# A change to a kernel

A Trainium2 kernel in Tile. Each change is traced through the code before it is run; then its result is given, and at the end why.

## The inputs

From the reference program:

~~~python
D_MODEL = 2048
BATCH = 1
SEQ = 512
DEPTH = 1
DEC_BATCH = 8
DEC_SEQ = 4
PAST_LEN = 2048
PAGE_SIZE = 128
N_META = 16
WINDOW = 128
BLOCK = 128
A_HEADS = 16
A_KV_HEADS = 4
A_GROUP = A_HEADS // A_KV_HEADS
A_HEAD_DIM = 64
A_ROT_DIM = A_HEAD_DIM // 4
A_ROPE_THETA = 500000.0
A_WIDTH = A_HEADS * A_HEAD_DIM
A_KV_WIDTH = A_KV_HEADS * A_HEAD_DIM
R_HEADS = 8
R_KEY_DIM = 128
R_VAL_DIM = 256
R_QK_WIDTH = R_HEADS * R_KEY_DIM
R_V_WIDTH = R_HEADS * R_VAL_DIM
R_ROPE_THETA = 10000.0
R_CHUNK = 128
EPS = 1e-6
GN_EPS = 1e-5
NEG_INF = -1e30
SPLITS = (A_WIDTH, A_KV_WIDTH, A_KV_WIDTH, A_WIDTH, R_QK_WIDTH, R_QK_WIDTH, R_V_WIDTH, R_V_WIDTH, D_MODEL, D_MODEL)
SPLIT_POINTS = tuple(int(s) for s in np.cumsum(SPLITS)[:-1])
IN_WIDTH = sum(SPLITS)
kernel_name = "hybrid_swa_sink_retention_meta_step"
_first_inputs = setup_inputs
_narrow_inputs = setup_inputs
~~~

The reference program's inputs, by name, type and shape:

~~~text
x_prompt: float32 [1, 512, 2048]
x_sample: float32 [8, 4, 2048]
cache_win_k: float32 [1, 8, 128, 4, 64]
cache_win_v: float32 [1, 8, 128, 4, 64]
state_ret: float32 [1, 8, 8, 128, 256]
meta_tokens: float32 [16, 2048]
norm_gain: float32 [1, 2048]
w_in: float32 [1, 2048, 12800]
q_norm_gain: float32 [1, 64]
k_norm_gain: float32 [1, 64]
attn_sinks: float32 [1, 16]
ret_gn_gain: float32 [1, 2048]
ret_gn_bias: float32 [1, 2048]
w_branch_attn: float32 [1, 1024, 2048]
w_branch_ret: float32 [1, 2048, 2048]
w_out: float32 [1, 2048, 2048]
~~~

## The kernel

This version passes the check below. Parts that the changes do not touch are left out, as marked.

~~~python
from contextlib import ExitStack
import numpy as np
import concourse.bass as bass
import concourse.tile as tile
from concourse import mybir
from concourse._compat import with_exitstack
F32 = mybir.dt.float32
F32R = mybir.dt.float32r
AF = mybir.ActivationFunctionType
ALU = mybir.AluOpType
AX = mybir.AxisListType
P = 128
D = 2048
NK = 16
SEQ = 512
NS = 32
NM = 16
TF = 560
TC = 544
NEG = -1e30
RH = 8
LG = np.log(1.0 - np.exp(np.linspace(np.log(1.0 / 32), np.log(1.0 / 512), RH))).astype(np.float32)
C_QA, C_KA, C_VA, C_ZA = 0, 1024, 1280, 1536
C_QR, C_KR, C_VR, C_ZR, C_GA, C_GR = 2560, 3584, 4608, 6656, 8704, 10752
def rope_angles(pos, rot, theta):
    half = rot // 2
    arg = np.float32(-np.log(theta) * 2.0) * np.arange(half, dtype=np.float32) / np.float32(rot)
    inv = np.exp(arg.astype(np.float64))
    ang = pos.astype(np.float32)[:, None] * inv.astype(np.float32)[None, :]
    a = ang.astype(np.float64)
    return np.cos(a).astype(np.float32), np.sin(a).astype(np.float32)
def shape_tables():
    f = np.float32
    t = {}
    t["c_ident"] = np.eye(P, dtype=f)
    pos = np.concatenate([16 + np.arange(SEQ), 2048 + np.tile(np.arange(4), 8), np.arange(NM)])
# ... lines 37 to 51 left out
    for b in range(8):
        for g in range(4):
            for r in range(32):
                row = 32 * g + r
                tt = r % 4
                if r >= 16:
                    sm[b, row] = 0
                    continue
                sm[b, row, :128] = np.where(np.arange(128) > tt, 0, NEG)
                sm[b, row, 128 + 4 * b:128 + 4 * b + tt + 1] = 0
# ... lines 62 to 76 left out
    for b in range(8):
        for t1 in range(4):
            for t2 in range(t1 + 1):
                col = 32 * (b % 4) + 4 * (b // 4) + t1
                for r in range(3):
                    sd[:, 32 * r + 4 * b + t2, col] = np.exp((t1 - t2) * lg) * ks
    t["c_sdec"] = sd.astype(f)
    wk = np.zeros((P, 2, RH), np.float64)
    wk[:, 0] = np.exp((127.0 - np.arange(P))[:, None] * lg[None]) * ks
    wk[:96, 1] = np.exp((3.0 - np.arange(96) % 4)[:, None] * lg[None]) * ks
    wk[96:112, 1] = np.exp((15.0 - np.arange(16))[:, None] * lg[None]) * ks
    mb = ((np.arange(P)[:, None] % 32) // 4 == np.arange(8)[None, :]) & (np.arange(P) < 96)[:, None]
    t["c_small"] = np.concatenate([wk.reshape(P, 16), mb], 1).astype(f)
    return t
TABLES = shape_tables()
@with_exitstack
def hybrid_step(ctx: ExitStack, tc: tile.TileContext, A, O):
    nc = tc.nc
    NSLOT = 45
    W_AHEAD = 3
    NACT = 3
    LAG = 2
    D2, D3, D4, DQ = 3, 5, 4, 7
    ctx.enter_context(tc.manual_schedule())
    const = ctx.enter_context(tc.tile_pool(name="const", bufs=1))
    slotp = ctx.enter_context(tc.tile_pool(name="slotp", bufs=NSLOT))
    spl = ctx.enter_context(tc.tile_pool(name="spl", bufs=4))
    k4 = ctx.enter_context(tc.tile_pool(name="k4", bufs=6))
    sm = ctx.enter_context(tc.tile_pool(name="sm", bufs=3))
    dram = ctx.enter_context(tc.tile_pool(name="dram", bufs=1, space=bass.MemoryType.DRAM))
    st_setup, st_att, st_ret = ExitStack(), ExitStack(), ExitStack()
    pmain = ctx.enter_context(tc.tile_pool(name="pmain", bufs=2, space=bass.MemoryType.PSUM))
    psetup = st_setup.enter_context(tc.tile_pool(name="psetup", bufs=4, space=bass.MemoryType.PSUM))
    att = st_att.enter_context(tc.tile_pool(name="att", bufs=1))
    pools = {}
    def slot(dt=F32, name="slot"):
        return slotp.tile([P, TF], dt, tag="slot", name=name)
    def t4(dt=F32, name="t4"):
        return k4.tile([P, 1024], dt, tag="k4", name=name)
    def psb(name="psb"):
        return pools["side"].tile([P, 512], F32, tag="ps", name=name)
    def psmain(name="pm"):
        return pmain.tile([P, 2, 512], F32, tag="pm", name=name)
    def cst(shape, name, src=None, dt=F32):
        t = const.tile(shape, dt, name=name)
        if src is not None:
            nc.sync.dma_start(t, src)
        return t
    def tr(out, in_, n=P):
        nc.tensor.transpose(out, in_, ident[:n, :n])
    def split(hi, lo, src, eng=nc.vector):
        nc.scalar.activation(out=hi, in_=src, func=AF.Copy)
        eng.tensor_tensor(out=lo, in0=src, in1=hi.bitcast(F32), op=ALU.subtract)
    def r3(ap, n):
        return ap.rearrange("p (a n) -> p a n", n=n)
    a_scr = dram.tile([8, P, TC], F32, name="a_scr")
    m_scr = dram.tile([NK, P, TC], F32, name="m_scr")
    g_scr = dram.tile([NK, P, TC], F32, name="g_scr")
    r_scr = dram.tile([NK, P, TC], F32, name="r_scr")
    s_scr = dram.tile([NK, P, TC], F32, name="s_scr")
# ... lines 137 to 142 left out
    def load_x(i, cs=range(4)):
        for c in cs:
            t = slot(name="xin")
            nc.sync.dma_start(t[:, :512], xp[i][:, c * 512:c * 512 + 512])
            xparts[i].append(t[:, :512])
    ident = const.tile([P, P], F32, name="ident")
    gains_r = const.tile([48, P], F32, name="gains_r")
    def load_ext():
        xparts[4] = []
        for c in range(2):
            t = t4(name="xext")
            cs = slice(c * 1024, c * 1024 + 1024)
            nc.sync.dma_start(t[0:NS], A["x_sample"].rearrange("b t d -> (b t) d")[:, cs])
            nc.sync.dma_start(t[NS:48], A["meta_tokens"][:, cs])
            xparts[4] += [t[:48, :512], t[:48, 512:1024]]
    def rsqrt(out, in_, scale, eps, n):
        p = in_.shape[0]
        nc.vector.tensor_scalar(out=out, in0=in_, scalar1=scale, scalar2=eps, op0=ALU.mult, op1=ALU.add)
        nc.gpsimd.tensor_tensor(out=out, in0=out, in1=nhalf[:p, :n], op=ALU.pow)
    gains = cst([P, 48], "gains")
# ... lines 163 to 166 left out
    def sq(i, c):
        n = P if i < 4 else 48
        junk = att.tile([P, 512], F32, name="xjunk", bufs=2)
        x = xparts[i][c]
        if c % 2 == 0:
            nc.scalar.activation(out=junk[:n, :512], in_=x, func=AF.Square, accum_out=ss[:n, i, c:c + 1])
        else:
            nc.vector.scalar_tensor_tensor(out=junk[:n, :512], in0=x, scalar=1.0, in1=x, op0=ALU.mult,
                                           op1=ALU.mult, accum_out=ss[:n, i, c:c + 1])
    def rstd_side():
        dg = slot(name="diag")
        nc.vector.tensor_tensor(out=r3(dg[:, :512], P), in0=ident.unsqueeze(1).to_broadcast([P, 4, P]),
                                in1=xrs[:, 0:4].unsqueeze(2).to_broadcast([P, 4, P]), op=ALU.mult)
        nc.vector.tensor_scalar(out=dg[:48, 512:], in0=ident[:48, :48], scalar1=xrs[:48, 4:5], scalar2=None, op0=ALU.mult)
        yield 4
        pr = psb("prow"), psb("prowx")
        nc.tensor.matmul(pr[0], ones, dg[:, :512])
        nc.tensor.matmul(pr[1][:, :48], ones[:48], dg[:48, 512:])
        nc.scalar.activation(out=rrow[:, :512], in_=pr[0], func=AF.Copy)
        nc.scalar.activation(out=rrow[:, 512:], in_=pr[1][:, :48], func=AF.Copy)
    XH, XL = [], []
    def make_x(k, half):
# ... lines 189 to 191 left out
        px = psetup.tile([P, 512], F32, tag="px", name="px")
        c0, c1 = (0, 256) if half == 0 else (256, TF)
# ... lines 194 to 202 left out
    def start(j0, j1):
        load_x(0)
        nc.sync.dma_start(ident, A["c_ident"])
        for i, nm in enumerate(("norm_gain", "ret_gn_gain", "ret_gn_bias")):
            nc.sync.dma_start(gains_r[16 * i:16 * i + 16], A[nm].rearrange("o (k p) -> (o k) p", p=P))
        load_x(1, range(0, 2))
        run_load(j0, 0)
        load_x(1, range(2, 4))
        run_load(j0, 1)
        load_x(2)
        load_ext()
        load_x(3)
        run_load(j1, 0)
        run_load(j1, 1)
        for t, src in late_loads:
            nc.sync.dma_start(t, src)
        for c in range(4):
            sq(0, c)
        pg = psetup.tile([P, 512], F32, tag="px", name="pg")
        tr(pg[:, :48], gains_r, 48)
        nc.vector.tensor_copy(gains, pg[:, :48])
        for k in range(3):
            make_x(k, 0)
        run_split(j0, 0)
        plan = ({1: "10 11", 4: "12 13", 12: "20", 13: "21", 14: "22", 15: "23"},
                {1: "40 41", 3: "42 43", 6: "30", 8: "31", 10: "32", 12: "33"})
        j0.cuts = ((0, 256), (256, TF))
        for k in range(NK):
            if k + 3 < NK:
                make_x(k + 3, 0)
            for o in plan[0].get(k, "").split():
                sq(int(o[0]), int(o[1]))
            if k >= LAG:
                run_mm(j0, k - LAG, (0,))
            if k in (1, 5, 8):
                run_split(j0, {1: 1, 5: 2, 8: 3}[k])
        for k in range(3):
            make_x(k, 1)
            if k < LAG:
                run_mm(j0, k + NK - LAG, (0,))
        for k in range(NK):
            run_mm(j0, k, (1,))
            if k + 3 < NK:
                make_x(k + 3, 1)
            for o in plan[1].get(k, "").split():
                sq(int(o[0]), int(o[1]))
            if k % 4 == 3:
                run_split(j1, k // 4, nc.gpsimd)
        nc.vector.tensor_reduce(out=xrs, in_=ss, axis=AX.X, op=ALU.add)
        rsqrt(xrs, xrs, 1.0 / D, 1e-6, 5)
        st_setup.close()
        pools["side"] = ctx.enter_context(tc.tile_pool(name="pside", bufs=4, space=bass.MemoryType.PSUM))
        side_add(rstd_side(), 12)
        j0.evac(None)
    late_loads = []
    def lcst(shape, name, src, pool=const):
        t = pool.tile(shape, F32, name=name)
        late_loads.append((t, src))
        return t
    mask = lcst([P, 288], "mask", A["c_mask"], pool=att)
    arope = lcst([P, 2, 5, 1, 16], "arope", A["c_arope"].rearrange("p (s a o d) -> p s a o d", s=2, a=5, o=1), pool=att)
    small = lcst([P, 24], "small", A["c_small"])
    qkg = att.tile([P, 2, 1, 64], F32, name="qkg")
    late_loads.append((qkg[:, 0], A["q_norm_gain"].unsqueeze(0).to_broadcast([P, 1, 64])))
    late_loads.append((qkg[:, 1], A["k_norm_gain"].unsqueeze(0).to_broadcast([P, 1, 64])))
    sinkb = lcst([P, 16], "sinkb", A["attn_sinks"].to_broadcast([P, 16]))
    sinkr = att.tile([P, 1], F32, name="sinkr")
    sel = lcst([16, P], "sel", A["c_sel"], pool=att)
    sinkc = lcst([16, 1], "sinkc", A["attn_sinks"].rearrange("o h -> h o"), pool=att)
    class Job:
        def __init__(self, w, c0, nk, rhs, n, evac, pre=None, need=None, kdone=None):
            self.w, self.c0, self.nk, self.rhs, self.n, self.evac = w, c0, nk, rhs, n, evac
            self.pre, self.need, self.kdone, self.cuts = pre, need, kdone, None
            self.ps = None
            self.nsteps = nk // 4
    def run_load(job, hf):
        if hf == 0:
            job.raw, job.wsp = {}, {}
            if job.pre:
                job.pre()
        raw = t4(name="wraw")
        nk, n = (2, 512) if job in outs else (8, P)
        wv = job.w[hf * nk * P:(hf + 1) * nk * P, job.c0:job.c0 + n].rearrange("(k p) c -> p k c", p=P)
        nc.sync.dma_start(r3(raw, n), wv)
        job.raw[hf] = raw
    def run_split(job, s, eng=nc.vector):
        if job in outs:
            src = r3(job.raw[s // 2], 512)[:, s % 2]
            if s % 2:
                hi, lo = (late(F32R, "wspl")[:, :512] for _ in range(2))
            else:
                wt = spl.tile([P, 2, 512], F32R, tag="spl", name="wspl")
                hi, lo = wt[:, 0], wt[:, 1]
        else:
            src = r3(job.raw[s // 2], P)[:, 4 * (s % 2):4 * (s % 2) + 4]
            wt = spl.tile([P, 2, 4, P], F32R, tag="spl", name="wspl")
            hi, lo = wt[:, 0], wt[:, 1]
        split(hi, lo, src, eng)
        job.wsp[s] = hi, lo
        if s % 2 == 1 and job not in outs:
            job.raw.pop(s // 2)
    def run_mm(job, k, hs=(0, 1)):
        if k == 0 and not job.ps:
            job.ps = psmain("pproj")
        ps = job.ps
        cuts = job.cuts or ((0, job.n), (job.n, 2 * job.n))
        wh, wl = (w[:, k % 4] for w in job.wsp[k // 4])
        xh, xl = job.rhs(k)
        st, en = k == 0, k == job.nk - 1
        for w, x, a, e in ((wh, xh, st, False), (wh, xl, False, False), (wl, xh, False, en)):
            for h in hs:
                c0, c1 = cuts[h]
                nc.tensor.matmul(ps[:, h, :c1 - c0], w, x[:, c0:c1], start=a, stop=e)
    outs = []
    waiting, active = [], []
    clock = [0]
    def side_add(gen, delay=2):
        waiting.append([gen, clock[0] + delay])
    def side_step(nact=NACT, force=False):
        while waiting and len(active) < nact:
            active.append(waiting.pop(0))
        best = None
        for e in list(active):
            if e[1] <= clock[0] or force:
                if best is None or e[1] < best[1]:
                    best = e
                if not force:
                    break
        if best is None:
            return bool(active)
        try:
            d = next(best[0])
            best[1] = clock[0] + (d or 2)
        except StopIteration:
            active.remove(best)
        return True
    def side_drain(cond=lambda: False):
        while not cond() and (active or waiting):
            side_step(force=True)
    def run_jobs(jobs):
        steps = [(j, s) for j in jobs + outs for s in range(j.nsteps)]
        halves = [(j, h) for j in jobs + outs for h in range(j.nsteps // 2)]
        start(jobs[0], jobs[1])
        loaded, done_ = 4, 8
        for i, (j, s) in enumerate(steps):
            if i < 4:
                continue
            ahead = min(i + W_AHEAD, len(steps) - 1)
            while done_ <= ahead:
                while loaded < min(done_ // 2 + 3, len(halves)):
                    run_load(*halves[loaded])
                    loaded += 1
                run_split(*steps[done_])
                done_ += 1
            if j in outs:
                out_step(j, s)
                continue
            if s == 0 and j.need:
                side_drain(j.need)
            for k in range(4 * s, 4 * s + 4):
                run_mm(j, k)
                if j.kdone:
                    j.kdone(k)
                if k == j.nk - 1:
                    j.evac(r3ps(j))
                clock[0] += 1
                side_step()
    def r3ps(job):
        return job.ps[:, :, :job.n]
    def xr(k):
        return XH[k], XL[k]
    def evac_copy(ps, dst, n):
        nc.scalar.activation(out=r3(dst[:, :2 * n], n), in_=ps, func=AF.Copy)
    def evac_norm(ps, dst, n):
        nc.vector.tensor_tensor(out=r3(dst[:, :2 * n], n), in0=ps, in1=r3(rrow[:, :2 * n], n), op=ALU.mult)
    KH, KL = [None] * 4, [None] * 4
    done = {}
    rt = {}
    kxT = att.tile([P, 2, 48], F32, name="kxT")
    V4 = att.tile([P, 1024], F32, name="v4a")
    V4v = r3(V4, 256)
    vx = att.tile([48, 256], F32, name="vx")
    vz = att.tile([P, 4, 2, 64], F32, name="vz")
    nc.gpsimd.memset(vz, 0.0)
    vms = att.tile([P, 4, P], F32R, name="vms")
    qz = att.tile([P, 1024], F32, name="qz")
    qzv = qz.rearrange("p (b g c) -> p b g c", b=8, g=4)
    nc.gpsimd.memset(qz, 0.0)
    szs = att.tile([P, 8, 32], F32, name="szs")
    def to_tokens(raw, next_):
        kt = att.tile([P, 5, P], F32, tag="kt", name="kt", bufs=2)
        pa, pb = psb("pta"), psb("ptb")
        for i in range(4):
            tr(pa[:, i * P:i * P + P], raw[:, i * P:i * P + P])
        w = next_
        tr(pb[:w, :P], raw[:, SEQ:SEQ + w])
        nc.gpsimd.memset(kt[:, 4], 1.0)
        nc.vector.tensor_tensor(out=kt[:, 0:4], in0=r3(pa, P), in1=xrs[:, 0:4].unsqueeze(2).to_broadcast([P, 4, P]),
                                op=ALU.mult)
        nc.vector.tensor_scalar(out=kt[:w, 4], in0=pb[:w, :P], scalar1=xrs[:w, 4:5], scalar2=None, op0=ALU.mult)
        return kt
    def norm_rope(kt, which):
        kv = kt.rearrange("p a (h d) -> p (a h) d", d=64)
        k4d = kt.rearrange("p a (h d) -> p a h d", d=64)
        sq = att.tile([P, 10, 64], F32, tag="sq", name="sq", bufs=1)
        nc.scalar.activation(out=sq, in_=kv, func=AF.Square)
        rs = sm.tile([P, 10, 1], F32, name="rs")
        rs2 = rs.rearrange("p a o -> p (a o)")
        nc.vector.tensor_reduce(out=rs2, in_=sq, axis=AX.X, op=ALU.add)
        rsqrt(rs2, rs2, 1.0 / 64, 1e-6, 10)
        yield 6
        nc.vector.tensor_tensor(out=kv, in0=kv, in1=rs.to_broadcast([P, 10, 64]), op=ALU.mult)
        nc.vector.tensor_tensor(out=kv, in0=kv, in1=qkg[:, which].to_broadcast([P, 10, 64]), op=ALU.mult)
        t1 = att.tile([P, 5, 2, 16], F32, name="rt1")
        t2 = att.tile([P, 5, 2, 16], F32, name="rt2")
        cc = arope[:, 0].to_broadcast([P, 5, 2, 16])
        nc.vector.tensor_tensor(out=t1, in0=k4d[:, :, :, 0:16], in1=cc, op=ALU.mult)
        for a, b in ((0, 8), (8, 0)):
            s = arope[:, 1, :, :, a:a + 8].to_broadcast([P, 5, 2, 8])
            nc.vector.tensor_tensor(out=t2[:, :, :, a:a + 8], in0=k4d[:, :, :, b:b + 8], in1=s, op=ALU.mult)
        nc.vector.tensor_tensor(out=k4d[:, :, :, 0:16], in0=t1, in1=t2, op=ALU.add)
    def k_side(n, raw):
        kt = to_tokens(raw, 48)
        yield 3
        yield from norm_rope(kt, 1)
# ... lines 428 to 437 left out
        for j in range(2):
            kh, kl = (att.tile([P, TF], F32R, tag="kk", name=q, bufs=8) for q in ("kh", "kl"))
# ... lines 440 to 450 left out
        for b in range(8):
            nc.sync.dma_start(O["win_k_sample"][0, b, 124:128, 2 * n:2 * n + 2, :],
                         kt[4 * b:4 * b + 4, 4].rearrange("p (h d) -> p h d", d=64))
    def v_side(n, raw):
        pa, pb = psb("pva"), psb("pvb")
        for i in range(4):
# ... lines 457 to 475 left out
    def pair_side(i, raw, get_sz):
# ... lines 477 to 485 left out
        Q = []
# ... lines 487 to 502 left out
    def block_side(i, blk, Q, st, get_sz):
        g = i // 2
        nkeys = 272 if blk else 144
        c0 = 144 * (blk - 1) if blk else 0
# ... lines 507 to 510 left out
        mx = sm.tile([P, 2], F32, name="mx")
        sums = sm.tile([P, 2], F32, name="sums")
# ... lines 513 to 521 left out
        nmx = sm.tile([P, 2], F32, name="nmx")
        es = sm.tile([P, 2], F32, name="es")
# ... lines 524 to 535 left out
        pc = sm.tile([P, 4, 2, NM], F32, tag="s512", name="pc", bufs=9)
# ... lines 537 to 543 left out
        PT = slot(name="PT")
# ... lines 545 to 553 left out
        for src, rh in ((V4v[:, max(blk - 1, 0), gs], 0), (V4v[:, blk, gs], P)):
# ... lines 555 to 577 left out
    def sample_load(b2):
        t, m = att.tile([P, 1024], F32, name="kvc", bufs=2), slot(name="smk")
        tv = t.rearrange("p (s b d) -> p s b d", s=2, b=2)
        for q, nm in enumerate(("k", "v")):
            nc.sync.dma_start(tv[:, q], A["cache_win_" + nm][0, 2 * b2:2 * b2 + 2].rearrange("b p h d -> p b (h d)"))
        mv = r3(m[:, :352], 176)
        nc.sync.dma_start(mv, A["c_smask"][2 * b2:2 * b2 + 2].rearrange("b p n -> p b n"))
        return tv[:, 0], tv[:, 1], mv
    smp = []
    def sample_side():
# ... lines 588 to 593 left out
        for b in range(8):
# ... lines 595 to 611 left out
            mx = sm.tile([P, 1], F32, name="smx")
            sums = sm.tile([P, 1], F32, name="ssum")
            nmx = sm.tile([P, 1], F32, name="snmx")
            es = sm.tile([P, 1], F32, name="ses")
# ... lines 616 to 628 left out
            PT = slot(name="sPT")
# ... lines 630 to 648 left out
        oas = att.tile([P, 8, 8, 4], F32, tag="oas", name="oas", bufs=1)
# ... lines 650 to 665 left out
        pools["ret"] = st_ret.enter_context(tc.tile_pool(name="ret", bufs=1))
        for i in range(2):
            rt["qp", i] = pools["ret"].tile([P, 4, 32], F32, name=f"qpad{i}")
            rt["qd", i] = pools["ret"].tile([P, 2, 4, 32], F32, name=f"qpd{i}")
            nc.gpsimd.memset(rt["qp", i], 0.0)
            nc.gpsimd.memset(rt["qd", i], 0.0)
        for i in range(3):
            rt["rep", i] = pools["ret"].tile([P, P], F32, name=f"rep{i}")
            nc.gpsimd.memset(rt["rep", i], 0.0)
        done["ret"] = True
    def copy_windows():
        for nm in ("k", "v"):
            nc.sync.dma_start(O[f"win_{nm}_sample"][0, :, 0:124], A[f"cache_win_{nm}"][0, :, 4:128])
    w_in = A["w_in"][0]
    def job_raw(c0, n, after):
        def ev(ps):
            t = slot(name="raw")
            if job.cuts:
                for h, (a, b) in enumerate(job.cuts):
                    nc.scalar.activation(out=t[:, a:b], in_=job.ps[:, h, :b - a], func=AF.Copy)
            else:
                evac_copy(ps, t, n)
            side_add(after(t), 3)
        job = Job(w_in, c0, NK, xr, n, ev)
        return job
    szt = {}
    def job_silu(c0, store):
        def ev(ps):
            t = slot(name="sz")
            evac_norm(ps, t, 272)
            nc.scalar.activation(out=t[:, :TC], in_=t[:, :TC], func=AF.Silu)
            store(t)
        return Job(w_in, c0, NK, xr, 272, ev)
    def job_gate(c0, scr, alloc=slot):
        def ev(ps):
            t = alloc(name="sg")
            evac_norm(ps, t, 272)
            nc.scalar.activation(out=t[:, :TC], in_=t[:, :TC], func=AF.Sigmoid)
            nc.sync.dma_start(scr, t[:, :TC])
        return Job(w_in, c0, NK, xr, 272, ev)
    jobs = []
    for n in range(2):
        jobs.append(job_raw(C_KA + n * P, 280, lambda t, n=n: k_side(n, t)))
    for n in range(2):
        jobs.append(job_raw(C_VA + n * P, 280, lambda t, n=n: v_side(n, t)))
    def mark(fn):
        jobs[-1].evac = (lambda e: (lambda ps: (e(ps), fn())))(jobs[-1].evac)
    for i in range(8):
# ... lines 714 to 719 left out
    def load_rope():
        rt["c"], rt["s"] = slot(name="rcos"), slot(name="rsin")
        nc.sync.dma_start(rt["c"][:, :TF], A["c_rcos"])
        nc.sync.dma_start(rt["s"][:, :TF], A["c_rsin"])
        for q in "cs":
            nc.gpsimd.tensor_tensor(out=rt[q][:, :TF], in0=rt[q][:, :TF], in1=rrow, op=ALU.mult)
    mark(load_rope)
    def job_rope(c0, n, store):
        def ev(ps):
            o, t = slot(name="rot"), slot(name="rtmp")
            c, s = r3(rt["c"][:, :2 * n], n), r3(rt["s"][:, :2 * n], n)
            ov, tv = r3(o[:, :2 * n], n), r3(t[:, :2 * n], n)
            nc.vector.tensor_tensor(out=ov, in0=ps, in1=c, op=ALU.mult)
            nc.vector.tensor_tensor(out=tv[0:64], in0=ps[64:128], in1=s[64:128], op=ALU.mult)
            nc.vector.tensor_tensor(out=tv[64:128], in0=ps[0:64], in1=s[0:64], op=ALU.mult)
            nc.gpsimd.tensor_tensor(out=o[:, :2 * n], in0=o[:, :2 * n], in1=t[:, :2 * n], op=ALU.add)
            store(o)
        return Job(w_in, c0, NK, xr, n, ev)
    def ret_side(h, R):
# ... lines 739 to 743 left out
        def r512(dt=F32, name="r512"):
            return rp_.tile([P, P], dt, tag="r512", name=name, bufs=7)
        def r1k(dt=F32, name="r1k"):
            return rp_.tile([P, 256], dt, tag="r1k", name=name, bufs=15)
        def r2k(dt=F32, name="r2k"):
            return rp_.tile([P, 512], dt, tag="r2k", name=name, bufs=7)
# ... lines 750 to 760 left out
        for t, src in zip(reps, (kT, R["v"][0], R["v"][1])):
# ... lines 762 to 801 left out
        kwm = rp_.tile([P, 1024], F32R, name="kwm")
# ... lines 803 to 805 left out
        Vh, Vl = t4(F32R, "rvh"), rp_.tile([P, 1024], F32R, name="rvl", bufs=1)
# ... lines 807 to 832 left out
        def split_state(c):
            Sh[c], Sl[c] = r1k(F32R, "Sh"), r1k(F32R, "Sl")
            split(Sh[c], Sl[c], S[c])
# ... lines 836 to 841 left out
        for c2 in range(2):
# ... lines 843 to 849 left out
            for c in (2 * c2, 2 * c2 + 1):
                S[c + 1] = r1k(name="S")
                nc.vector.scalar_tensor_tensor(out=S[c + 1], in0=S[c], scalar=g128,
                                               in1=pu[:, (c % 2) * 256:(c % 2) * 256 + 256],
                                               op0=ALU.mult, op1=ALU.add)
            for c in (2 * c2 + 1, 2 * c2 + 2):
                if c < 4:
# ... lines 857 to 859 left out
        pos = psb("rso")
        nc.tensor.matmul(pos[:, :256], itr, vst, start=True, stop=False, skip_group_check=True)
        for b in range(8):
            r = 32 * (b % 4)
            nc.tensor.matmul(pos[r:r + 8, :256], qpd[:, b // 4, b % 4, 0:8], Sts[b // 4][:, b % 4], start=False,
                             stop=b >= 4, skip_group_check=True)
        yield 3
        for b2 in range(4):
            pu = psb("rsu")
            for b in (2 * b2, 2 * b2 + 1):
                nc.tensor.matmul(pu[:, (b % 2) * 256:(b % 2) * 256 + 256], kwv[:, b], vst)
            sv = Sts[b2 // 2][:, 2 * (b2 % 2):2 * (b2 % 2) + 2]
            nc.vector.scalar_tensor_tensor(out=sv, in0=sv, scalar=g4, in1=r3(pu, 256), op0=ALU.mult, op1=ALU.add)
            yield 2
            if b2 % 2 == 1:
                bs = slice(4 * (b2 // 2), 4 * (b2 // 2) + 4)
                nc.sync.dma_start(O["ret_sample"][0, bs, h].rearrange("b p e -> p b e"), Sts[b2 // 2])
        on = rp_.tile([P, 1024], F32, name="on")
        onv = r3(on, 256)
        ons = r1k(name="ons")
        def gnorm(srcs, dsts):
            k = len(srcs)
            st = sm.tile([P, 2, 6], F32, name="gst")
            mv = sm.tile([P, 2, 2], F32, name="gmv")
            rs = sm.tile([P, 2], F32, name="grs")
            for i, s in enumerate(srcs):
                nc.vector.bn_stats(out=st[:, i], in_=s)
                nc.vector.bn_aggr(out=mv[:, i], in_=st[:, i])
            rsqrt(rs[:, :k], mv[:, :k, 1], 1.0, 1e-5, k)
            yield
            for i, s in enumerate(srcs):
                nc.vector.tensor_scalar(out=dsts[i], in0=s, scalar1=mv[:, i, 0:1], scalar2=rs[:, i:i + 1],
                                        op0=ALU.subtract, op1=ALU.mult)
        yield from gnorm([pos[:, :256]], [ons])
        for c2 in range(2):
            po = psb("ro")
            for c in (2 * c2, 2 * c2 + 1):
                cs = slice(c * P, c * P + P)
                o = po[:, (c % 2) * 256:(c % 2) * 256 + 256]
                for q, (w, x) in enumerate(((innh, Vhv[:, c]), (innh, Vlv[:, c]), (innl, Vhv[:, c]),
                                            (qdh, Sh[c]), (qdh, Sl[c]), (qdl, Sh[c]))):
                    nc.tensor.matmul(o, w[:, cs], x, start=q == 0, stop=q == 5)
            yield from gnorm([po[:, :256], po[:, 256:512]], [onv[:, 2 * c2], onv[:, 2 * c2 + 1]])
            yield 2 + 3 * c2
        for n in range(2):
# ... lines 905 to 908 left out
            tr(pts[:, :P], ons[:, n * P:n * P + P])
            rp = slot(name="rprime")
            gg, gb = gains[:, 16 + kt_:17 + kt_], gains[:, 32 + kt_:33 + kt_]
            nc.scalar.activation(out=rp[:, :512], in_=pt, func=AF.Identity, scale=gg, bias=gb)
            ptv = pts[:, :P].rearrange("p (b a t) -> p a b t", b=4, t=4)
            nc.vector.tensor_scalar(out=rp[:, 512:TC].rearrange("p (a b t) -> p a b t", a=2, t=4), in0=ptv[:, 0:2],
                                    scalar1=gg, scalar2=gb, op0=ALU.mult, op1=ALU.add)
            nc.gpsimd.tensor_tensor(out=rp[:, :TC], in0=rp[:, :TC], in1=sz[n][:, :TC], op=ALU.mult)
            nc.sync.dma_start(r_scr[kt_], rp[:, :TC])
            yield
        done["r", h] = True
        if h == RH - 1:
            yield 1
            st_ret.close()
            pools["late"] = ctx.enter_context(tc.tile_pool(name="late", bufs=19))
            done["late"] = True
    for h in range(RH):
        R = {"v": {}, "z": {}}
        jobs.append(job_rope(C_KR + h * P, 280, lambda t, R=R: R.__setitem__("k", t)))
        jobs.append(job_rope(C_QR + h * P, 272, lambda t, R=R: R.__setitem__("q", t)))
        for n in range(2):
            jobs.append(job_silu(C_ZR + (2 * h + n) * P, lambda t, R=R, n=n: R["z"].__setitem__(n, t)))
        for n in range(2):
            def ev(ps, R=R, n=n, h=h):
                t = slot(name="rvraw")
                evac_norm(ps, t, 280)
                R["v"][n] = t
                if n == 1:
                    side_add(ret_side(h, R))
            jobs.append(Job(w_in, C_VR + (2 * h + n) * P, NK, xr, 280, ev))
    RHI, RLO, AH, AL = [], [], [], []
    def late(dt=F32, name="late"):
        return pools["late"].tile([P, TC], dt, tag="late", name=name)
    def load_split(scr, n, hs, ls, cond, alloc=slot):
        while not cond():
            yield
        ahead = []
        for k in range(n + 2):
            if k < n:
                t = slot(name="ld")
                nc.sync.dma_start(t[:, :TC], scr[k])
                ahead.append(t)
                yield
            if k >= 2:
                t = ahead[k - 2]
                h, l = alloc(F32R, "fh"), alloc(F32R, "fl")
                split(h[:, :TC], l[:, :TC], t[:, :TC])
                hs.append(h)
                ls.append(l)
                yield
    for n in range(8, NK):
        jobs.append(job_gate(C_GA + n * P, s_scr[n]))
    mark(lambda: side_add(load_split(a_scr, 8, AH, AL, lambda: done.get("late"), late)))
    for n in range(NK):
        jobs.append(job_gate(C_GR + n * P, g_scr[n]))
    mark(lambda: side_add(load_split(r_scr, NK, RHI, RLO, lambda: True)))
    def job_ya(n):
        t = {}
        def pre():
            t[0] = slot(name="sga")
            nc.sync.dma_start(t[0][:, :TC], s_scr[n])
        def ev(ps):
            tv = r3(t[0][:, :TC], 272)
            nc.vector.tensor_tensor(out=tv, in0=ps, in1=tv, op=ALU.mult)
            nc.sync.dma_start(m_scr[n], t[0][:, :TC])
        return Job(A["w_branch_attn"][0], n * P, 8, lambda k: (AH[k], AL[k]), 272, ev, pre=pre,
                   need=lambda: len(AH) == 8)
    for n in range(NK):
        jobs.append(job_ya(n))
    M32 = []
    MH, ML, MS = [], [], []
    EARLY = 5
    def split_m(k):
        h, l = slot(F32R, "mh"), slot(F32R, "ml")
        split(h[:, :512], l[:, :512], M32[k][:, :512])
        if not MS:
            MS.append(slot(name="ms"))
        nc.gpsimd.tensor_copy(MS[0][:, 32 * k:32 * k + 32], M32[k][:, 512:TC])
        MH.append(h)
        ML.append(l)
    def job_yr(n):
        t = {}
        def pre():
            t["s"], t["m"] = t4(name="sgl"), late(name="m1l")
            nc.sync.dma_start(t["s"][:, :TC], g_scr[n])
            nc.sync.dma_start(t["m"][:, :TC], m_scr[n])
        def ev(ps):
            s, m = t["s"], t["m"]
            sv = r3(s[:, :TC], 272)
            nc.vector.tensor_tensor(out=sv, in0=ps, in1=sv, op=ALU.mult)
            nc.vector.tensor_tensor(out=m[:, :TC], in0=m[:, :TC], in1=s[:, :TC], op=ALU.add)
            M32.append(m)
            if n < EARLY or n == NK - 1:
                split_m(n)
        def kdone(k):
            RHI[k] = RLO[k] = None
            if k + EARLY < NK - 1:
                split_m(k + EARLY)
        return Job(A["w_branch_ret"][0], n * P, NK, lambda k: (RHI[k], RLO[k]), 272, ev, pre=pre,
                   need=lambda: len(RHI) == NK, kdone=kdone if n == NK - 1 else None)
    for n in range(NK):
        jobs.append(job_yr(n))
    banks = []
    xsm = A["x_sample"].rearrange("b t d -> (b t) d")
    ysm = O["y_sample"].rearrange("b t d -> (b t) d")
    def out_mm(j, blk, k):
        wh, wl = j.wsp[k]
        h, l = (m[k][:, blk * P:blk * P + P] for m in (MH, ML))
        for i, (x, w) in enumerate(((h, wh), (h, wl), (l, wh))):
            nc.tensor.matmul(j.banks[blk], x, w, start=k == 0 and i == 0, stop=k == NK - 1 and i == 2)
    def out_sample(j, k0):
        for g in range(4):
            k = k0 + g
            nc.tensor.matmul(j.banks[4][32 * g:32 * g + 32], MS[0][:, 32 * k:32 * k + 32],
                             r3(j.raw[k // 2], 512)[:, k % 2], start=k0 == 0, stop=k0 == NK - 4, skip_group_check=True)
            if g % 2:
                j.raw.pop(k // 2)
    def out_load(j):
        cs = slice(j.c0, j.c0 + 512)
        for blk in range(4):
            t = late(name="xres")
            nc.sync.dma_start(t[:, :512], A["x_prompt"][0, blk * P:blk * P + P, cs])
            j.x.append(t[:, :512])
        t = late(name="xs")
        nc.sync.dma_start(t[:NS, :512], xsm[:, cs])
        j.x.append(t[:NS, :512])
    def out_evac(j, blk):
        cs = slice(j.c0, j.c0 + 512)
        o, x = j.banks[blk], j.x[blk]
        if blk < 4:
            n = 2 if j is outs[-1] and blk == 3 else 1
            for i in range(n):
                c = slice(i * 512 // n, (i + 1) * 512 // n)
                nc.vector.tensor_tensor(out=x[:, c], in0=o[:, c], in1=x[:, c], op=ALU.add)
                nc.sync.dma_start(O["y_prompt"][0, blk * P:blk * P + P, cs][:, c], x[:, c])
        else:
            for i in range(4):
                nc.vector.tensor_tensor(out=x, in0=o[32 * i:32 * i + 32], in1=x, op=ALU.add)
            nc.sync.dma_start(ysm[:, cs], x)
    def out_step(j, s):
        if not banks:
            side_drain()
            banks.extend(psb(f"pout{i}") for i in range(4))
            for i in range(2):
                t = psmain(name=f"pout{4 + i}")
                banks.extend(t[:, q] for q in range(2))
        if s == 0:
            j.x, j.banks = [], [banks[i] for i in ((0, 1, 2, 3, 4), (6, 7, 0, 1, 5), (2, 3, 6, 7, 4),
                                                   (0, 1, 2, 3, 5))[outs.index(j)]]
        if s == 6:
            out_load(j)
        last = j is outs[-1]
        if not last or s < NK - 4:
            for blk in range(4):
                out_mm(j, blk, s)
        if s % 4 == 3:
            out_sample(j, s - 3)
        if s == NK - 1:
            for blk in (4, 0, 1, 2, 3) if last else range(5):
                if last and blk < 4:
                    for k in range(NK - 4, NK):
                        out_mm(j, blk, k)
                out_evac(j, blk)
    for c in range(4):
        j = Job(A["w_out"][0], c * 512, NK, None, 0, None)
        j.nsteps = NK
        outs.append(j)
    run_jobs(jobs)
    side_drain()
_INS = ["x_prompt", "x_sample", "cache_win_k", "cache_win_v", "state_ret", "meta_tokens", "norm_gain", "w_in",
        "q_norm_gain", "k_norm_gain", "attn_sinks", "ret_gn_gain", "ret_gn_bias", "w_branch_attn",
        "w_branch_ret", "w_out"]
_OUTS = [("y_prompt", (1, 512, 2048)), ("y_sample", (8, 4, 2048)), ("win_k_prompt", (1, 1, 128, 4, 64)),
         ("win_v_prompt", (1, 1, 128, 4, 64)), ("ret_prompt", (1, 1, 8, 128, 256)),
         ("win_k_sample", (1, 8, 128, 4, 64)), ("win_v_sample", (1, 8, 128, 4, 64)),
         ("ret_sample", (1, 8, 8, 128, 256))]
def kernel(**inputs):
    import concourse.bacc as bacc
    from concourse.bass_utils import run_bass_kernel_spmd
    nc = bacc.Bacc("TRN2", target_bir_lowering=False, num_devices=1)
    arrays, ins, outs = {}, {}, {}
    for name in _INS:
        arrays[name] = np.ascontiguousarray(inputs[name])
    arrays.update(TABLES)
    for name, a in arrays.items():
        ins[name] = nc.dram_tensor(name, a.shape, mybir.dt.from_np(a.dtype), kind="ExternalInput").ap()
    for name, shape in _OUTS:
        outs[name] = nc.dram_tensor("o_" + name, shape, F32, kind="ExternalOutput").ap()
    with tile.TileContext(nc) as tc:
        hybrid_step(tc, ins, outs)
    r = run_bass_kernel_spmd(nc, [arrays], core_ids=[0])
    return tuple(r.results[0]["o_" + name] for name, _ in _OUTS)
~~~

## The check

Each version is built for the chip and then run in the instruction-level simulator with its race detector on. The run must end, and the outputs must be finite and agree with the reference within bounds. A version can fail by a data race, a semaphore race, a deadlock, NaN or inf, wrong values, a read of memory that it has not written, or a refusal by the build. The simulator fills memory that was never written with NaN and refuses most reads of bytes that still belong to an earlier tile. Tile gives a tile its slot at its first write; tiles of one tag take their slots in the order in which the code first writes them, while other ready work may be reordered; a deadlock over slots is found when the kernel is built.

## Change 1, to the kernel above

~~~diff
--- before.py
+++ after.py
@@ -93,6 +93,9 @@
 def hybrid_step(ctx: ExitStack, tc: tile.TileContext, A, O):
     nc = tc.nc
     NSLOT = 45
+    NLATE = 35
+    NRAW = 6
+    NSPL = 4
     W_AHEAD = 3
     NACT = 3
     LAG = 2
@@ -273,11 +276,96 @@
         def __init__(self, w, c0, nk, rhs, n, evac, pre=None, need=None, kdone=None):
             self.w, self.c0, self.nk, self.rhs, self.n, self.evac = w, c0, nk, rhs, n, evac
             self.pre, self.need, self.kdone, self.cuts = pre, need, kdone, None
-            self.ps = None
+            self.ps, self.raw = None, None
             self.nsteps = nk // 4
+    class Pair:
+        STEPS = ((1, 0, True), (6, 1, True), (5, 2, True), (7, 1, False), (2, 0, False), (4, 1, False), (3, 2, False))
+        nsteps = 7
+        count = [0]
+        def __init__(self, w, c0, nk, rhs, n, evac, pre=None, need=None):
+            self.w, self.c0, self.nk, self.rhs, self.n, self.evac = w, c0, nk, rhs, n, evac
+            self.pre, self.need = pre, need
+            self.raw, self.wsp = {}, {}
+            self.y = None
+    pair_banks = []
+    def pair_load(job, q):
+        f, k = ((0, 0), (1, 0), (1, 1), (0, 1))[q]
+        kh = job.nk // 2
+        t = t4(name="wraw")
+        wv = job.w[k * kh * P:(k + 1) * kh * P, job.c0 + f * P:job.c0 + f * P + P].rearrange("(k p) c -> p k c", p=P)
+        nc.sync.dma_start(r3(t[:, :kh * P], P), wv)
+        job.raw[q] = t[:, :kh * P]
+    def wsum(out, a, b):
+        nc.vector.tensor_tensor(out=out, in0=a, in1=b, op=ALU.add)
+    def pair_split(job, s):
+        n = job.nk // 2 * P
+        r = job.raw
+        if s == 0:
+            r["x"] = t4(name="wsum")[:, :n]
+            wsum(r["x"], r[0], r[1])
+            src = r[0]
+        elif s == 1:
+            wsum(r[0], r["x"], r[2])
+            src = r[0]
+        elif s == 2:
+            wsum(r[1], r[1], r[2])
+            src = r.pop(1)
+        elif s == 3:
+            src = r.pop("x")
+        elif s == 4:
+            wsum(r[0], r[0], r[3])
+            src = r.pop(3)
+        elif s == 5:
+            src = r.pop(2)
+        else:
+            src = r.pop(0)
+        hi, lo = (spl.tile([P, 1024], F32R, tag="spl", name="wspl")[:, :n] for _ in range(2))
+        split(hi, lo, src)
+        job.wsp[s] = r3(hi, P), r3(lo, P)
+    def pair_step(job, s):
+        if s == 0:
+            if not pair_banks:
+                for i in range(2):
+                    t = psmain(name=f"pp{i}")
+                    pair_banks.extend(t[:, q] for q in range(2))
+            c = 3 * Pair.count[0]
+            Pair.count[0] += 1
+            job.ps = [pair_banks[(c + i) % 4][:, :job.n] for i in range(3)]
+            job.y = job.pre()
+        n = job.n
+        form, bank, fresh = Pair.STEPS[s]
+        wh, wl = job.wsp.pop(s)
+        kh = job.nk // 2
+        for k in range(kh):
+            xh, xl = job.rhs(form, k)
+            for i, (w, x) in enumerate(((wh, xh), (wh, xl), (wl, xh))):
+                nc.tensor.matmul(job.ps[bank], w[:, k], x, start=fresh and k == 0 and i == 0,
+                                 stop=k == kh - 1 and i == 2, skip_group_check=True)
+            if k % 2:
+                clock[0] += 1
+                side_step()
+        a, b, d = job.ps
+        (y0a, y0b), (y1a, y1b) = ((y[:, :n], y[:, n:2 * n]) for y in job.y)
+        if s == 0:
+            nc.scalar.activation(out=y1a, in_=a, func=AF.Copy)
+        elif s == 1:
+            nc.vector.tensor_tensor(out=y0b, in0=b, in1=y1a, op=ALU.add)
+        elif s == 3:
+            nc.vector.tensor_tensor(out=y1b, in0=b, in1=y1a, op=ALU.add)
+            nc.vector.scalar_tensor_tensor(out=y1b, in0=d, scalar=-1.0, in1=y1b, op0=ALU.mult, op1=ALU.subtract)
+        elif s == 4:
+            nc.scalar.activation(out=y0a, in_=a, func=AF.Copy)
+        elif s == 5:
+            nc.vector.scalar_tensor_tensor(out=y1a, in0=b, scalar=-1.0, in1=y1a, op0=ALU.mult, op1=ALU.subtract)
+        elif s == 6:
+            nc.vector.tensor_tensor(out=y0b, in0=d, in1=y0b, op=ALU.add)
+        if s in job.evac:
+            job.evac[s]()
     def run_load(job, hf):
+        if isinstance(job, Pair):
+            return pair_load(job, hf)
         if hf == 0:
-            job.raw, job.wsp = {}, {}
+            job.raw, job.wsp = job.raw or {}, {}
             if job.pre:
                 job.pre()
         raw = t4(name="wraw")
@@ -286,6 +374,8 @@
         nc.sync.dma_start(r3(raw, n), wv)
         job.raw[hf] = raw
     def run_split(job, s, eng=nc.vector):
+        if isinstance(job, Pair):
+            return pair_split(job, s)
         if job in outs:
             src = r3(job.raw[s // 2], 512)[:, s % 2]
             if s % 2:
@@ -341,19 +431,46 @@
             side_step(force=True)
     def run_jobs(jobs):
         steps = [(j, s) for j in jobs + outs for s in range(j.nsteps)]
-        halves = [(j, h) for j in jobs + outs for h in range(j.nsteps // 2)]
+        loads = [(j, h) for j in jobs + outs for h in range(4 if isinstance(j, Pair) else j.nsteps // 2)]
         start(jobs[0], jobs[1])
         loaded, done_ = 4, 8
+        def held(job, s):
+            return 2 if isinstance(job, Pair) else (s + 1) % 2 if job in outs else 1
+        def load_more():
+            nonlocal loaded
+            while loaded < len(loads):
+                job = loads[loaded][0]
+                live = sum(len(j.raw) for j in seen if j.raw)
+                if isinstance(job, Pair) or job in outs:
+                    spare = any(isinstance(j, Pair) and j.raw and not j.begun for j in seen + [job])
+                    if live + spare >= NRAW:
+                        return
+                elif live >= 3:
+                    return
+                if job not in seen:
+                    job.begun = False
+                    job.raw = {}
+                    seen.append(job)
+                run_load(*loads[loaded])
+                loaded += 1
+        seen = [jobs[0], jobs[1]]
         for i, (j, s) in enumerate(steps):
             if i < 4:
                 continue
-            ahead = min(i + W_AHEAD, len(steps) - 1)
-            while done_ <= ahead:
-                while loaded < min(done_ // 2 + 3, len(halves)):
-                    run_load(*halves[loaded])
-                    loaded += 1
+            while done_ <= min(i + W_AHEAD, len(steps) - 1):
+                if sum(held(*steps[q]) for q in range(i, done_ + 1)) > NSPL:
+                    break
+                load_more()
                 run_split(*steps[done_])
+                steps[done_][0].begun = True
                 done_ += 1
+                load_more()
+            seen[:] = [q for q in seen if q.raw or not getattr(q, "begun", True)]
+            if isinstance(j, Pair):
+                if s == 0 and j.need:
+                    side_drain(j.need)
+                pair_step(j, s)
+                continue
             if j in outs:
                 out_step(j, s)
                 continue
@@ -920,7 +1037,7 @@
         if h == RH - 1:
             yield 1
             st_ret.close()
-            pools["late"] = ctx.enter_context(tc.tile_pool(name="late", bufs=19))
+            pools["late"] = ctx.enter_context(tc.tile_pool(name="late", bufs=NLATE))
             done["late"] = True
     for h in range(RH):
         R = {"v": {}, "z": {}}
@@ -961,7 +1078,41 @@
     mark(lambda: side_add(load_split(a_scr, 8, AH, AL, lambda: done.get("late"), late)))
     for n in range(NK):
         jobs.append(job_gate(C_GR + n * P, g_scr[n]))
-    mark(lambda: side_add(load_split(r_scr, NK, RHI, RLO, lambda: True)))
+    mark(lambda: side_add(load_forms(r_scr, 8, RF)))
+    free_slots = [NSLOT - 7]
+    def ftile(dt, name):
+        if free_slots[0]:
+            free_slots[0] -= 1
+            return slot(dt, name)
+        return late(dt, name)
+    RF = []
+    def load_forms(scr, nkh, forms):
+        h = 272
+        for k in range(nkh):
+            t1, t2 = slot(name="ld"), slot(name="ld")
+            nc.sync.dma_start(t1[:, :TC], scr[k])
+            nc.sync.dma_start(t2[:, :TC], scr[k + nkh])
+            yield 2 if k else 8
+            u, t = t4(name="fu"), t4(name="ft")
+            b11, b12, b21, b22 = t1[:, :h], t1[:, h:TC], t2[:, :h], t2[:, h:TC]
+            nc.vector.tensor_tensor(out=u[:, :h], in0=b11, in1=b12, op=ALU.subtract)
+            nc.vector.scalar_tensor_tensor(out=u[:, h:TC], in0=u[:, :h], scalar=-1.0, in1=b22, op0=ALU.mult,
+                                           op1=ALU.subtract)
+            nc.vector.tensor_tensor(out=t[:, :h], in0=b22, in1=b12, op=ALU.subtract)
+            nc.vector.scalar_tensor_tensor(out=t[:, h:TC], in0=u[:, h:TC], scalar=-1.0, in1=b21, op0=ALU.mult,
+                                           op1=ALU.subtract)
+            yield 2
+            f = {}
+            one = ftile(F32R, "f1")
+            split(one[:, :h], one[:, h:TC], b11)
+            f[1] = one[:, :h], one[:, h:TC]
+            for src, (p, q) in ((t2, (2, 3)), (u, (5, 6)), (t, (7, 4))):
+                hi, lo = ftile(F32R, "fh"), ftile(F32R, "fl")
+                split(hi[:, :TC], lo[:, :TC], src[:, :TC])
+                f[p] = hi[:, :h], lo[:, :h]
+                f[q] = hi[:, h:TC], lo[:, h:TC]
+                yield 2
+            forms.append(f)
     def job_ya(n):
         t = {}
         def pre():
@@ -977,37 +1128,50 @@
         jobs.append(job_ya(n))
     M32 = []
     MH, ML, MS = [], [], []
-    EARLY = 5
+    def mtile(name):
+        return slot(F32R, name)
     def split_m(k):
-        h, l = slot(F32R, "mh"), slot(F32R, "ml")
+        h, l = mtile("mh"), mtile("ml")
         split(h[:, :512], l[:, :512], M32[k][:, :512])
         if not MS:
             MS.append(slot(name="ms"))
         nc.gpsimd.tensor_copy(MS[0][:, 32 * k:32 * k + 32], M32[k][:, 512:TC])
         MH.append(h)
         ML.append(l)
-    def job_yr(n):
+    def job_yr(q):
         t = {}
         def pre():
-            t["s"], t["m"] = t4(name="sgl"), late(name="m1l")
-            nc.sync.dma_start(t["s"][:, :TC], g_scr[n])
-            nc.sync.dma_start(t["m"][:, :TC], m_scr[n])
-        def ev(ps):
-            s, m = t["s"], t["m"]
-            sv = r3(s[:, :TC], 272)
-            nc.vector.tensor_tensor(out=sv, in0=ps, in1=sv, op=ALU.mult)
-            nc.vector.tensor_tensor(out=m[:, :TC], in0=m[:, :TC], in1=s[:, :TC], op=ALU.add)
-            M32.append(m)
-            if n < EARLY or n == NK - 1:
-                split_m(n)
-        def kdone(k):
-            RHI[k] = RLO[k] = None
-            if k + EARLY < NK - 1:
-                split_m(k + EARLY)
-        return Job(A["w_branch_ret"][0], n * P, NK, lambda k: (RHI[k], RLO[k]), 272, ev, pre=pre,
-                   need=lambda: len(RHI) == NK, kdone=kdone if n == NK - 1 else None)
-    for n in range(NK):
-        jobs.append(job_yr(n))
+            t["y"] = [late(name="y") for _ in range(2)]
+            return t["y"]
+        def fetch():
+            t["s"], t["m"] = [slot(name="sgl") for _ in range(2)], [late(name="m1l") for _ in range(2)]
+            for i in range(2):
+                nc.sync.dma_start(t["s"][i][:, :TC], g_scr[2 * q + i])
+                nc.sync.dma_start(t["m"][i][:, :TC], m_scr[2 * q + i])
+        def finish(i):
+            y, m = t["y"][i][:, :TC], t["m"][i][:, :TC]
+            nc.vector.tensor_tensor(out=y, in0=y, in1=t["s"][i][:, :TC], op=ALU.mult)
+            nc.vector.tensor_tensor(out=m, in0=m, in1=y, op=ALU.add)
+            M32.append(t["m"][i])
+        def first():
+            finish(1)
+            if q == NK // 2 - 1:
+                for k in range(8, NK - 2):
+                    split_m(k)
+        def last():
+            finish(0)
+            M32[-2:] = M32[:-3:-1]
+            if q == NK // 2 - 1:
+                split_m(NK - 2)
+                split_m(NK - 1)
+        def some():
+            if q == NK // 2 - 1:
+                for k in range(8):
+                    split_m(k)
+        return Pair(A["w_branch_ret"][0], 2 * q * P, NK, lambda p, k: RF[k][p], 272,
+                    {2: fetch, 4: some, 5: first, 6: last}, pre=pre, need=lambda: len(RF) == 8)
+    for q in range(NK // 2):
+        jobs.append(job_yr(q))
     banks = []
     xsm = A["x_sample"].rearrange("b t d -> (b t) d")
     ysm = O["y_sample"].rearrange("b t d -> (b t) d")
@@ -1085,7 +1249,7 @@
 def kernel(**inputs):
     import concourse.bacc as bacc
     from concourse.bass_utils import run_bass_kernel_spmd
-    nc = bacc.Bacc("TRN2", target_bir_lowering=False, num_devices=1)
+    nc = bacc.Bacc("TRN2", target_bir_lowering=False, num_devices=1, dynamic_dma_scratch_size=1024)
     arrays, ins, outs = {}, {}, {}
     for name in _INS:
         arrays[name] = np.ascontiguousarray(inputs[name])
~~~

### Trace

1. Hunks in order.
   - Constants NLATE=35, NRAW=6, NSPL=4.
   - `Job.raw` starts as None. The new class `Pair` has 7 steps over 3 PSUM banks.
   - `pair_load` and `pair_split` use tag k4 (6 bufs) and tag spl (4 bufs). `pair_step` uses both pm tiles (4 banks).
   - `run_load` and `run_split` dispatch to the Pair versions.
   - `run_jobs` gains `held`, `load_more` and `seen`.
   - The late pool goes from 19 to 35 bufs.
   - `load_forms` replaces the `load_split` of r_scr. It uses slot, late and k4.
   - `job_yr` handles two output blocks per job. `split_m` is called from the last pair.
   - `dynamic_dma_scratch_size=1024`.

2. Algebra. The loads give r0=A11, r1=A21, r2=A22, r3=A12 (rows are output blocks, columns are contraction halves).
   - The forms are f1=B11, f5=B11-B12, f6=-(B22-B12+B11), f7=B22-B12, f4=B22-B12+B11-B21, f2=B21, f3=B22.
   - s0: bank a = A11·B11 =: P1, and y1a=P1.
   - s1: weights x+r2 = A11+A21+A22, bank b = P6, y0b=P1+P6.
   - s2: (A21+A22)·f5 = P5 in bank d.
   - s3: b += (A11+A21)·f7. b+y1a expands to -A21B11-A22(B22-B12+B11). `in0=d, scalar=-1.0 ... subtract` gives A21B12+A22B22, which is C22.
   - s4: a += A12·B21 is C11.
   - s5: b += A22·f4, and -b-y1a = A21B11+A22B21, which is C21.
   - s6: d += (A11+A12+A21+A22)·B22, and d+y0b = A11B12+A12B22, which is C12.
   All four quadrants are right.

3. Are weight tiles overwritten too early? s0 splits r0 before s1's `wsum(r[0], r["x"], r[2])`. s2 pops r1 after its split. s4 adds r3 into r0 before s6 reads it. Tile orders these reads and writes by access, so the values are as computed above.

4. PSUM. Pair 0 uses banks 0,1,2, pair 1 uses 3,0,1, and pair 2 uses 2,3,0. `start=fresh and k == 0 and i == 0` fires once per bank per pair. Later steps add on set bits, and the Trainium skill says `last_mm` has no effect and a synchronised mid-group read is allowed. No two groups share a bank at once: pair 0 last reads bank 0 at s4, before pair 1's s1 starts it afresh. Each Vector evacuation has one PSUM input, which that skill's PSUM page permits. At the outs, both pm tiles have had their last read at pair 7's s6.

5. spl, 4 slots. A Pair step takes 2, an ordinary step 1, an even out step 1. At ya15 s0: 1+1+2=4, so pair 0 s0 is split; one more gives 6 and breaks. At pair step i: 2+2=4. At pair 7 s6: 2+1+0+1=4. The current step is always already split, so `job.wsp.pop(s)` finds its entry.

6. k4, 6 slots, steady pairs.
   - After A's s0, raws {0,1,2,3,x} make 5. `spare` is False because B has no raw yet, so B0 loads: 6.
   - s2 leaves 5, and with spare that is 6: stop.
   - s3 leaves 4, B1 loads. s4, B2. s5, B3.
   - s6 leaves 4; with spare 5, C0 loads: 5. B's s0 then takes x: 6.
   The peak is 6, and every r key is loaded before its use.

7. Does `load_forms` (fu, ft) collide with pair raws in k4? Pair loads begin at ya job 11, step i=22: raws 13,14,15 plus q0,q1 make 5. With the last gate ending at clock C, forms' first call is at C+2, the second at C+10, and from k=1 the loads fall at C+8+10k. For k=7 fu and ft are taken at C+80 and last read at C+86. Job 11 starts at C+89. So the 5 raws and the two temporaries do not overlap, provided no other generator takes turns. The a_scr generator needs `done["late"]` and about 18 turns, with 256 gate clocks after it was queued. The margin is narrow but in order. Earlier in ya, 3 raws plus 2 is 5.

8. Slots, 45, in ya. Forms take at most `NSLOT - 7` = 38, and ld takes 2, reallocated only after the previous k is fully split. sga: at i=2m, jobs m and m+1 are split and raws m+2..m+4 are loaded, giving 5. 38+5+2=45 exactly. It fits because `elif live >= 3` stops the next load. The last w_in gate has already read XH and XL by code order.

9. Late, 35. Forms need 56 tiles: 38 in slots and 18 in late. With AH/AL 16 that is 34. In pairs AH/AL are gone: q=6 holds 18+12+2+2=34; q=7 s0 holds 18+14+2=34. Does fetch at q=7 s2 make 36? It runs after s2's matmuls, when forms 1,6,5 have had their last read, freeing 8 late tiles (k5 u two, k6 three, k7 three). That leaves 10+2+16=28, so no cycle.

10. Last pair in slots. At s4 the one and u tiles have freed 6+10, so 22 forms + 2 sgl + 17 (mh, ml for 0..7, ms) = 41. At s5 the t tiles free 10 and sgl[1] frees 1, so 12+1+17+12=42. At s6 all form slots are gone. No over-subscription.

11. M32 order. `first` appends block 2q+1, `last` appends 2q, and `M32[-2:] = M32[:-3:-1]` swaps them. At q=7, `some` splits 0..7, `first` splits 8..13 (complete from earlier pairs), `last` 14 and 15. MH indices match k. y1b exists from s3 and y1a from s5 before `finish(1)`; y0a from s4 and y0b from s6 before `finish(0)`.

12. `load_more` bookkeeping. Could a re-added job lose data? `job.raw = {}` happens only if the job left `seen`, which requires an empty raw. wsp is reset only at hf==0. Outs keep raws until `out_sample` pops; at a step s=3 about 4 are needed and 6 allowed.

13. Space. slotp 45×2240=100800, spl 16384, k4 24576, late 35×2176=76160: 217920 bytes. The partition has 229376; less a scratch of 1024, 228352. About 10.4 KB remains for const and sm. Printed tiles there come to roughly 10 KB (s512 4608, other sm about 1.3 KB, const about 4 KB with rrow), but the declarations of ones, rrow, ss and nhalf are among omitted lines, so the total cannot be closed. The printed DMAs are issued from sync, and that queue keeps no descriptor ring in the SBUF carveout, so the smaller scratch starves none of them.

14. Weighing. The algebra, tile lives and PSUM groups close. The riskiest access is the k4 pair load beside fu/ft, closed by `if live + spare >= NRAW` together with the clock count of step 7. The remaining doubts are a build refusal for space and a slot deadlock. The forecast is that the version passes.

Verdict before the run: it passes the check (chance of passing: 81 in 100).

### Result

The version passed the check.

## Why change 1 passed

A near version deadlocked:

~~~text
DeadlockException: Deadlock detected!
Tile ft_16955 (needed by I-16958, InstTensorTensor from kernel.py::1101) is waiting for a slot of tag 'slot' of pool 'slotp' (bufs=45); all of that tag's slots are held by f1_16368, f1_16469, f1_16567, f1_16675, f1_16773, f1_16874, fh_16371, fh_16390, fh_16406, fh_16472, fh_16488, fh_16514, fh_16570, fh_16596, fh_16612, fh_16678, fh_16694, fh_16713, fh_16776, fh_16795, fh_16811, fh_16877, fl_16372, fl_16391, fl_16407, fl_16473, fl_16489, fl_16515, fl_16571, fl_16597, fl_16613, fl_16679, fl_16695, fl_16714, fl_16777, fl_16796, fl_16812, fu_16954, ld_16935, ld_16936, sga_16585, sga_16664, sga_16 [cut]
[cut]
~~~

From that version to this one:

~~~diff
--- before.py
+++ after.py
@@ -1080,5 +1080,5 @@
         jobs.append(job_gate(C_GR + n * P, g_scr[n]))
     mark(lambda: side_add(load_forms(r_scr, 8, RF)))
-    free_slots = [NSLOT - 8]
+    free_slots = [NSLOT - 7]
     def ftile(dt, name):
         if free_slots[0]:
@@ -1094,5 +1094,5 @@
             nc.sync.dma_start(t2[:, :TC], scr[k + nkh])
             yield 2 if k else 8
-            u, t = slot(name="fu"), slot(name="ft")
+            u, t = t4(name="fu"), t4(name="ft")
             b11, b12, b21, b22 = t1[:, :h], t1[:, h:TC], t2[:, :h], t2[:, h:TC]
             nc.vector.tensor_tensor(out=u[:, :h], in0=b11, in1=b12, op=ALU.subtract)
~~~

A place without slack is the tag `slot` (45 buffers) while `load_forms` runs beside the `job_ya` jobs. `free_slots = [NSLOT - 7]` lets the forms keep 38 slots, the two `ld` tiles take 2, and five `sga` tiles take 5, which makes 45. The five come from two jobs already split plus three live raws, bounded by `elif live >= 3`. It fits only because `u, t = t4(name="fu"), t4(name="ft")` draws the temporaries from the six k4 buffers, where three raws plus two make 5.

The near version took both from `slot` and gave the forms `NSLOT - 8` = 37. Its message prints 6 `f1`, 16 `fh` and 15 `fl` (37), two `ld` and `fu_16954`, which is 40 holders. The last names before the cut are `sga` tiles, and the five that the code gives complete 45. `ft_16955` would be the forty-sixth.

The forms stay until the pairs read them. The `sga` tiles are released by `job_ya` evacuations, likely behind the waiting instruction I-16958 in Vector order. The message supplies the rule: a tile waits while every slot of its tag is held. The code supplies the counts. Tile found this while building, so no program reached a chip.

The trace in hindsight. The forecast was right. Step 8 decided it: 38+2+5=45, and the near version's printed holders support that count. Step 7 covers where `fu` and `ft` went; recounted, k=7 takes them at C+80 and reads them last at C+86, while job 11 starts at C+89.

Step 12 is false in "happens only if the job left `seen`": `if job not in seen` also fires at a job's first load, when `raw` is None or empty. Its conclusion stands. Step 6 is false where it loads B0 after A's s0 with `spare` False: the next pair's first raw already loads before that split, with `spare` True, as the step's own last bullet has it for C0; the peak of 6 stands. Step 3 is false in "s2 pops r1 after its split": `src = r.pop(1)` comes before `split(hi, lo, src)`, which is harmless because the pop only drops the dictionary entry.

Step 7 rested on no other generator taking turns. Step 13's total rested on left-out declarations. The pass settles both the space and the slot doubts for the build. The algebra, late-pool count (34 of 35) and M32 order recount correctly.

To carry over. When a change lets long-lived tiles fill a shared tag up to a computed budget, add every short-lived tile of that tag alive at the same moment, including those that prefetching jobs hold, and compare with `bufs`. If temporaries move to another tag, recount that tag at the same moment.
